# A change to a kernel

A Trainium2 kernel in raw Bass. Each change is traced through the code before it is run; then its result is given, and at the end why.

## The inputs

From the reference program:

~~~python
D_MODEL = 1024
BATCH = 1
SEQ = 512
DEPTH = 2
N_MIXERS = 2
N_MLA_LAYERS = (DEPTH + 1) // 2
N_DIL_LAYERS = DEPTH // 2
MLA_HEADS = 16
MLA_NOPE = 64
MLA_ROPE = 32
MLA_QK = MLA_NOPE + MLA_ROPE
MLA_V = 64
Q_LORA = 3 * D_MODEL // 8
KV_LORA = D_MODEL // 4
MLA_IN = Q_LORA + KV_LORA + MLA_ROPE
ROPE_THETA = 10000.0
Q_BLOCK = 128
DIL_GROUPS = ((128, 1), (512, 4), (2048, 16))
N_DIL_GROUPS = len(DIL_GROUPS)
DIL_HEADS = 16
DIL_HEAD_DIM = 64
DIL_IN = N_DIL_GROUPS * 3 * DIL_HEADS * DIL_HEAD_DIM
N_BUCKETS = 32
MAX_DISTANCE = 1024
D_FF = 4 * D_MODEL
N_MOD = 6
EPS = 1e-6
N_EVEN = (DEPTH + 1) // 2
N_ODD = DEPTH // 2
D_MIX = D_MODEL
A_DK = 128
A_DV = 128
A_WIDTH = D_MIX // 2
A_HEADS = A_WIDTH // A_DK
A_IN = 5 * A_WIDTH
HGRN_CHUNK = 32
B_DH = 64
B_WIDTH = D_MIX - A_WIDTH
B_HEADS = B_WIDTH // B_DH
DECAY_LORA = 64
AAA_LORA = 64
GATE_LORA = 128
B_SPLIT = (B_WIDTH, B_WIDTH, B_WIDTH, DECAY_LORA, DECAY_LORA, AAA_LORA, AAA_LORA, GATE_LORA)
B_IN = sum(B_SPLIT)
def setup_inputs(seed=0):
    out = dict(first_inputs(seed))
    for name, value in second_inputs(seed + 1).items():
        if name != "x":
            out[name + "_2"] = value
    return out
def setup_inputs(seed=0):
    import zlib
    import numpy as np
    out = dict(_drawn_inputs(seed))
    spreads = {}
    factors = {'norm_mix': 5.898,
     'mla_g_qa': 8.0,
     'mla_g_kva': 4.549,
     'mla_g_q': 8.0,
     'mla_g_k': 8.0,
     'dil_g_q': 8.0,
     'dil_g_k': 8.0,
     'final_g_2': 3.057}
    for name, (base, spread) in spreads.items():
        noise = np.random.default_rng([zlib.crc32(name.encode()), seed]).standard_normal(out[name].shape)
        drawn = base * np.exp(spread * noise) if base else spread * noise
        out[name] = jnp.asarray(drawn.astype(out[name].dtype))
    for name, factor in factors.items():
        out[name] = (out[name] * factor).astype(out[name].dtype)
    return out
~~~

## The kernel

This version passes the check below. Parts that the changes do not touch are left out, as marked.

~~~python
import math
from contextlib import ExitStack
from dataclasses import dataclass
import numpy as np
import concourse.bass as bass
from concourse import mybir
from concourse.alu_op_type import AluOpType as ALU
F32 = mybir.dt.float32
F32R = mybir.dt.float32r
I32 = mybir.dt.int32
ACT = mybir.ActivationFunctionType
AX = mybir.AxisListType
LN, EXP, SIGMOID = "natural_log", "exp_and_others", "sigmoid_and_others"
LN_EXP = "natural_log_exp_and_others"
P = 128
SEQ, D = 512, 1024
KT = D // P
TT = SEQ // P
# ... lines 19 to 36 left out
def piece_thresholds():
    nb = N_BUCKETS // 2
    exact = nb // 2
    first = list(range(exact))
# ... lines 41 to 57 left out
    same = (p // CHUNK) == (q // CHUNK)
# ... lines 59 to 91 left out
class Signals:
# ... lines 93 to 101 left out
    def at(self, name, n):
        return n + self.base[name]
# ... lines 104 to 107 left out
    def passed(self, **counts):
        for name, n in counts.items():
            self[name]
            self.base[name] += n
# ... lines 112 to 115 left out
class Kernel:
    def __init__(self, nc, ctx, ins, consts, out):
        self.nc, self.ctx, self.ins, self.consts, self.out = nc, ctx, ins, consts, out
        self.sg = Signals(nc, ctx)
        def sb(name, shape, dt=F32):
            return ctx.enter_context(nc.sbuf_tensor(name, shape, dt))
        self.xT = sb("xT", [P, KT, SEQ])
# ... lines 123 to 133 left out
        self.yT = sb("yT", [P, KT, SEQ])
# ... lines 135 to 142 left out
        self.gain = sb("gain", [P, KT])
        self.cond = sb("cond", [P, 2, KT])
        self.rs = sb("rs", [P, SEQ])
        self.eps = sb("eps", [P, 4])
        self.reset = sb("reset", [P, SEQ])
        self.tmp = sb("tmp", [P, 6, SEQ])
        self.ps = ctx.enter_context(nc.psum_tensor("ps", [P, 8, SEQ], F32))
# ... lines 150 to 161 left out
        at = self.pcol[name] + i
        return self.cols[:, at:at + n]
    def start(self):
        nc, sg, ins = self.nc, self.sg, self.ins
# ... lines 166 to 185 left out
        loads, at = [], 0
# ... lines 187 to 201 left out
        first = ("small", "ident", "ones")
        EARLY = 8
        PAIRS = 8
        tiles = [(g, p) for p in range(PAIRS) for g in (0, 1)] + [(2, p) for p in range(PAIRS)]
        width = lambda g: 8 * (256, P, 32)[g]
        chunks = lambda g: max(width(g) // 512, 1)
        before = lambda x: sum(chunks(g) for g, _ in tiles[:x])
# ... lines 209 to 218 left out
        with nc.Block() as block:
            @block.sync
            def _(sp):
                sp.dma_start(pos_i, ins["positions"][0:1, :].to_broadcast([P, SEQ])).then_inc(sg["pos_all"], 16)
# ... lines 223 to 247 left out
                sp.wait_ge(sg["const_in"], sg.at("const_in", 16 * (len(RESIDENT) - len(first))))
            @block.scalar
            def _(act):
                act.wait_ge(sg["rows_clear"], sg.at("rows_clear", 1))
                for dst, src in loads:
                    act.dma_start(dst, src).then_inc(sg["rows_in"], 16)
# ... lines 254 to 274 left out
                for k in range(KT):
                    act.wait_ge(sg["x_T"], sg.at("x_T", k + 1))
                    nc.scalar.activation(self.xT[:, k, :], self.ps[:, 6 + k % 2, :], ACT.Copy).then_inc(sg["xT_ready"], 1)
                for x in range(3, len(tiles)):
                    out(x)
                    if x - 3 < KT:
# ... lines 281 to 283 left out
                        nc.scalar.activation(self.tmp[:, k % 2, :], self.xT[:, k, :], ACT.Square).then_inc(sg["x_squared"], 1)
# ... lines 285 to 354 left out
            def _(pe):
# ... lines 356 to 383 left out
                    nc.tensor.transpose(self.ps[:, 6 + g % 2, 0:P], rows[:, g, :], self.c["ident"][:])\
# ... lines 385 to 402 left out
                        nc.tensor.matmul(self.ps[:, 7, :], self.c["ones"][:], self.tmp[:, k % 2, :], start=k == 0, stop=k == KT - 1)\
# ... lines 404 to 416 left out
                pe.sem_inc(sg["out_free"], KT)
        sg.passed(ada_sum=1)
        sg.over(cond=2, early_used=EARLY, early_out=1, **{f"early_in{n}": 16 * len(range(n, EARLY, SLOTS)) for n in range(SLOTS)},
                rows_clear=1, x_in=16, const_in=16 * (len(RESIDENT) - len(first)), rows_in=16 * n_loads, cols_ready=6, sig_c=2,
                rows_T=6, x_T=KT, xT_ready=KT, pos_all=16, small_in=16, table_clear=1, table_in=16 * 20, ident_in=32,
                points=len(tiles), padded=1, x_squared=KT, x_summed=KT,
                bias_full=before(len(tiles)), bias_copied=before(len(tiles)))
# ... lines 424 to 429 left out
    def load_unit(self, sp, n, s, parts):
        sg = self.sg
        sp.wait_ge(sg["w_split"], sg.at("w_split", n + 1))
        for dst, src in parts:
            sp.dma_start(dst, src).then_inc(sg[f"w_in{s}"], 16)
# ... lines 435 to 448 left out
    def round_unit(self, eng, copy, n, in_slot, s, parts=1):
        sg = self.sg
        eng.wait_ge(sg[f"w_in{s}"], sg.at(f"w_in{s}", in_slot * (16 * parts)))
# ... lines 452 to 461 left out
        sg = self.sg
# ... lines 463 to 479 left out
    def unit_by_pass(self, pe, u, out, freed):
        sg = self.sg
        for k in range(2):
            h = 2 * u + k
            pe.wait_ge(sg["shifted"], sg.at("shifted", h + 1 - KT))
            for b in range(TURN):
                if h == 0:
                    pe.wait_ge(sg["out_free"], sg.at("out_free", freed(b)))
# ... lines 488 to 503 left out
    def stream_products(self, pe, turns, normed=False):
        sg = self.sg
        def body(i, z):
            for u in range(UNITS):
# ... lines 508 to 513 left out
                for b in range(TURN):
                    if u == 0:
                        pe.wait_ge(sg["out_free"], sg.at("out_free", i * TURN + b + 1))
# ... lines 517 to 524 left out
    def stream_done(self, turns, parts=1, normed=False):
        n = UNITS * turns
        self.sg.passed(unit_done=n, w_in0=8 * n * parts, w_in1=8 * n * parts, w_hi=n, w_split=n,
                       out_full=(TURN - 1) * turns, out_free=TURN * turns)
# ... lines 529 to 535 left out
    def evacuate(self, eng, turns, op):
        def body(i, z):
            for b in range(TURN):
                self.out_ready(eng, i, b)
                op(i * TURN + b, self.ps[:, z * TURN + b, :]).then_inc(self.sg["out_free"], 1)
# ... lines 541 to 545 left out
    def ada_slot(self, layer, s, n):
        home = self.h_free if layer == 0 else self.yT
        return home[:].rearrange("p k s -> p (k s)")[:, s * 2048:s * 2048 + n]
    def ada_source(self, layer, k, lo, n):
        if layer < 2:
            return self.ins["ada_w"][layer, bass.ts(k, P), lo:lo + n]
        return self.ins["ada_w_2"][layer - 2, lo // (3 * D), bass.ts(k, P), lo % (3 * D):lo % (3 * D) + n]
    def ada_sums(self, pe, bank, first=0, end=48, layer=0, signal=True):
        acc = self.ada_acc(layer)
        for m in range(first, end):
            last = self.nc.tensor.matmul(self.ps[:, bank, m:m + 1], acc[:, m * P:(m + 1) * P], self.c["ones"][:, 0:1],
# ... lines 557 to 559 left out
    def ada_parts(self, pe, layer, first, bank):
        acc = self.ada_acc(layer)
        for c in range(4):
            last = self.nc.tensor.matmul(self.ps[32 * c:32 * c + 32, bank, :], self.c["ones"][:, 0:32],
                                         acc[:, first * P + SEQ * c:first * P + SEQ * (c + 1)], start=True, stop=True)
        return last
    def ada_turn(self, pe, copied, bank):
        for i in range(4):
            last = self.nc.tensor.transpose(self.ps[:, bank, i * P:(i + 1) * P], copied[:, i * P:(i + 1) * P], self.c["ident"][:])
        return last
    def ada_bias_turned(self, layer, bank, first):
        bias = self.col("ada_b", layer * 48, 48) if layer < 2 else self.col("ada_b_2", (layer - 2) * 48, 48)
        square = lambda x: x[:, first:first + 16].rearrange("p (c i) -> p c i", c=4)
        return self.nc.vector.tensor_tensor(square(self.mod[:, layer, :]),
                                            self.ps[:, bank, :].rearrange("p (i c r) -> p c i r", i=4, c=4)[:, :, :, 0],
                                            square(bias), ALU.add)
    def ada_bias(self, layer, bank, first=0, end=48):
        bias = self.col("ada_b", layer * 48, 48) if layer < 2 else self.col("ada_b_2", (layer - 2) * 48, 48)
        return self.nc.vector.tensor_tensor(self.mod[:, layer, first:end], self.ps[:, bank, first:end], bias[:, first:end], ALU.add)
    ADA_UNITS = [(k, 2048 * g) for g in range(3) for k in range(KT)]
    def ada_unit_load(self, sp, layer, n):
        k, lo = self.ADA_UNITS[n]
        if n >= 2:
            sp.wait_ge(self.sg["ada_used"], self.sg.at("ada_used", n - 1))
        for part in range(2 if layer >= 2 and lo < 3 * D < lo + 2048 else 1):
            if layer >= 2 and lo < 3 * D < lo + 2048:
                at, m = (lo, 3 * D - lo) if part == 0 else (3 * D, lo + 2048 - 3 * D)
            else:
                at, m = lo, 2048
            sp.dma_start(self.ada_slot(layer, n % 2, 2048)[:, at - lo:at - lo + m], self.ada_source(layer, k, at, m))\
                .then_inc(self.sg[f"ada_in{n % 2}"], 16)
    def ada_unit_add(self, v, layer, n):
        acc, b = self.ada_acc(layer), 0 if layer < 2 else 1
        k, lo = self.ADA_UNITS[n]
        loads = sum(16 * (2 if layer >= 2 and l < 3 * D < l + 2048 else 1) for _, l in self.ADA_UNITS[n % 2:n + 1:2])
        v.wait_ge(self.sg[f"ada_in{n % 2}"], self.sg.at(f"ada_in{n % 2}", loads))
        src, dst = self.ada_slot(layer, n % 2, 2048), acc[:, lo:lo + 2048]
        if k == 0:
            last = self.nc.vector.tensor_scalar(dst, src, self.cond[:, b, k:k + 1], None, ALU.mult)
        else:
            last = self.nc.vector.scalar_tensor_tensor(dst, src, self.cond[:, b, k:k + 1], dst, ALU.mult, ALU.add)
        last.then_inc(self.sg["ada_used"], 1)
        v.wait_ge(self.sg["ada_used"], self.sg.at("ada_used", n + 1))
    def ada_units_done(self, layer):
        loads = [sum(16 * (2 if layer >= 2 and l < 3 * D < l + 2048 else 1) for _, l in self.ADA_UNITS[s::2]) for s in range(2)]
        self.sg.passed(ada_used=24, ada_in0=loads[0], ada_in1=loads[1])
    def first_units(self, parts=1):
        unit = [lambda act, n=n: self.round_unit(act, self.act_copy, n, n // 2 + 1, n % 2, parts) for n in range(3)]
        return unit[:1], unit[1:2], {4: unit[2]}
    def norm_after(self, block, g, layer, sub, bank, split, ada=None, ahead=None, ada_more=None, lo=None, early=0):
        nc, sg = self.nc, self.sg
        shift = lambda k: self.mod[:, layer, 24 * sub + k:24 * sub + k + 1]
        dst = self.yT if split or layer is None else self.hT
# ... lines 613 to 620 stand in the diff
            begun, between, among = ahead or ([], [], {})
            def squares(first, end):
                for k in range(first, end):
                    act.wait_ge(sg["out_free"], sg.at("out_free", KT + k + 1))
                    nc.scalar.activation(self.yT[:, k, :], self.xT[:, k, :], ACT.Square).then_inc(sg["squares"], 1)
            nc.scalar.preload_act_table_set(LN_EXP)
            squares(0, early)
            for unit in begun:
                unit(act)
            squares(early, KT)
# ... lines 631 to 639 stand in the diff
                    nc.scalar.activation(self.h_hi[:, k, :] if split else dst[:, k, :], dst[:, k, :], ACT.Identity,
                                         bias=shift(k)).then_inc(sg["shifted"], 1)
                    if k in among:
                        among[k](act)
        def keep_clock(to, count):
            for _ in range(count):
                nc.tensor.matmul(self.ps[:, to % KT, 0:P], self.c["ones"][:], self.c["ident"][:], start=True, stop=True)
        @block.tensor
# ... lines 648 to 675 stand in the diff
                    for x in range(2):
                        self.ada_parts(pe, ada, 16 + 16 * x, (bank + KT - 2 + x) % KT).then_inc(sg["ada_later"], 1)
# ... lines 678 to 691 stand in the diff
                v.drain()
# ... lines 693 to 713 stand in the diff
        sg = self.sg
        act.wait_ge(sg["unit_done"], sg.at("unit_done", units - UNITS + 1 + 2))
        act.wait_ge(sg["made"], sg.at("made", r + 1))
        self.act_copy(self.h_hi[:, r, :], row).then_inc(sg["h_hi"], 1)
    def first_weights(self, act, r, units, parts):
        sg = self.sg
        act.wait_ge(sg[f"w_in{r}"], sg.at(f"w_in{r}", 16 * parts * (units // 2) + 16))
        act.wait_ge(sg["unit_done"], sg.at("unit_done", units + r + 1))
        self.act_copy(self.w_hi[:, r, :], self.w_raw[:, r, :]).then_inc(sg["w_hi"], 1)
    def first_rest(self, v, r, row):
        sg = self.sg
        v.wait_ge(sg["h_hi"], sg.at("h_hi", r + 1))
        self.nc.vector.tensor_tensor(self.h_lo[:, r, :], row, self.h_hi[:, r, :].bitcast(F32), ALU.subtract)\
            .then_inc(sg["h_lo"], 1)
    def project_back(self, block, W, rhs, n_in, layer, sub, first_bank=0, made=None, ada=None, tail=None, act_rows=0, dve_rows=0, ahead=KT):
        nc, sg = self.nc, self.sg
        src = W.rearrange("(k p) c -> k p c", p=P)
        per = n_in if n_in == KT else 2
        turns = n_in // per
        bank = lambda m: (m + first_bank) % KT
        def loop(eng, body, ends=False):
            if turns == 1:
                for j in range(per):
                    body(j, j == 0, j == per - 1, j, j // 2 + 1)
                return
            first = 1 if ends else 0
            if ends:
                for j in range(per):
                    body(j, j == 0, False, j, 1)
            with eng.Fori(first, turns - first) as i:
                for j in range(per):
                    body(i * per + j, False, False, j, i + 1)
# ... lines 746 to 749 left out
        def _(sp):
            if ada is None:
                loop(sp, lambda n, first, last, j, c: self.load_unit(sp, n, j % 2, [(self.w_raw[:, j % 2, :], src[n])]))
            else:
                done, count = ada.at, len(self.ADA_UNITS)
                for n in range(n_in):
                    self.load_unit(sp, n, n % 2, [(self.w_raw[:, n % 2, :], src[n])])
                    while (done - ada.at) * n_in < (count - ada.at) * (n + 1):
                        self.ada_unit_load(sp, ada.layer, done)
                        done += 1
        @block.scalar
        def _(act):
            def body(n, first, last, j, c):
                if isinstance(n, int) and n < act_rows:
                    return
                if tail is not None:
                    tail[0](act, n)
                self.round_unit(act, self.act_copy, n, c, j % 2)
                if made is not None and made(n, j) is not None:
# ... lines 769 to 772 left out
        def _(pool):
            loop(pool, lambda n, first, last, j, c: self.rest_unit(pool, n, j % 2))
        @block.tensor
        def _(pe):
            def body(n, first, last, j, c, begin=0, stop=KT):
                pe.wait_ge(sg["w_split"], sg.at("w_split", n + 1 + 2))
                pe.wait_ge(sg["h_lo"], sg.at("h_lo", n + 1))
                for m in range(begin, stop):
                    if first:
                        pe.wait_ge(sg["out_free"], sg.at("out_free", m + 1))
# ... lines 783 to 799 left out
        def _(v):
# ... lines 801 to 819 left out
            for m in range(KT):
# ... lines 821 to 824 left out
                nc.vector.scalar_tensor_tensor(
                    self.xT[:, m, :], self.ps[:, bank(m), :], self.mod[:, layer, m + 24 * sub + 16:m + 24 * sub + 17],
                    self.xT[:, m, :], ALU.mult, ALU.add).then_inc(sg["out_free"], 1)
        sg.passed(unit_done=n_in, w_in0=8 * n_in, w_in1=8 * n_in, w_hi=n_in, w_split=n_in, out_full=KT - 1,
                  h_hi=n_in, h_lo=n_in)
        if ada is not None:
            self.ada_units_done(ada.layer)
    def mlp(self, block, layer, ada):
        nc, sg = self.nc, self.sg
        tiles = D_FF // P
# ... lines 835 to 859 left out
        def _(v):
            def body(i, z, end=False):
                def square(b):
                    f = i * TURN + b
                    v.wait_ge(sg["out_free"], sg.at("out_free", KT + f + 1))
                    nc.vector.tensor_tensor(h1[:, f, :], h1[:, f, :], h1[:, f, :], ALU.mult).then_inc(sg["made"], 1)
                for b in range(TURN):
                    self.out_ready(v, i, b)
                    nc.vector.tensor_scalar(h1[:, i * TURN + b, :], self.ps[:, z * TURN + b, :], 0.0, None, ALU.max)\
                        .then_inc(sg["out_free"], 1)
# ... lines 870 to 882 left out
        self.stream_done(turns, normed=True)
        self.project_back(block, self.ins["mlp_w2"][layer], lambda k: h1[:, k, :], tiles, layer, 1,
                          TURN * (turns % 2), lambda n, j: sg.at("made", n + 1), ada, dve_rows=2)
        sg.passed(made=tiles)
    def finish(self, block, src):
        nc, sg = self.nc, self.sg
        xo = self.work(0, (TT, D))
        @block.tensor
        def _(pe):
            for t in range(TT):
                for half in range(2):
# ... lines 894 to 896 left out
                    if t == 0:
                        pe.wait_ge(sg["normed"], sg.at("normed", 4 * half + 4 - KT))
# ... lines 899 to 919 left out
    def mla(self, block, g, layer):
        nc, sg, ins = self.nc, self.sg, self.ins
        PAIRS, WQ, WK = HEADS // 2, 3 * 2 * P, 2 * P
        at = lambda n: self.at_big + 4 * n
# ... lines 924 to 939 left out
        sq_a, sq_b, spread = held[:, 4, :], held[:, 5, :], held[:, 6, :]
# ... lines 941 to 959 left out
        blk, ident, ones = self.c["blk64"], self.c["ident"][:], self.c["ones"]
# ... lines 961 to 965 left out
        def _(sp):
            def load(p):
# ... lines 968 to 973 left out
                for h in range(2):
                    src = w_qb[2 * p + h]
                    b = P + 64 * h
                    for dst, part in ((wq[:, :, 64 * h:64 * h + NOPE], src[:, :, 0:NOPE]),
# ... lines 978 to 981 left out
                        sp.dma_start(dst, part).then_inc(sg[f"head_w{s}"], 16)
# ... lines 983 to 986 left out
            sp.dma_start(pos_i, ins["positions"][0:1, :].to_broadcast([P, SEQ])).then_inc(sg["pos_in"], 16)
# ... lines 988 to 990 left out
            for dst, name in ((gq, "mla_g_q"), (gk, "mla_g_k")):
                col = ins[name].rearrange("a d -> d a")
                for h in range(2):
                    sp.dma_start(dst[64 * h:64 * h + 64, 0:1], col[0:NOPE]).then_inc(sg["mla_g"], 16)
                for q in range(4):
                    sp.dma_start(dst[32 * q:32 * q + 32, 1:2], col[NOPE:QK]).then_inc(sg["mla_g"], 16)
# ... lines 997 to 1008 left out
        def _(pe):
            pe.wait_ge(sg["mla_w_in"], sg.at("mla_w_in", 16 * KT))
            for k in range(KT):
                pe.wait_ge(sg["shifted"], sg.at("shifted", k + 1))
# ... lines 1013 to 1115 left out
            def spread_sums(p):
# ... lines 1117 to 1124 left out
                last.then_inc(sg["spread"], 1)
# ... lines 1126 to 1183 left out
        def _(act):
            for k in range(KT):
                act.wait_ge(sg["normed"], sg.at("normed", k + 1))
                nc.scalar.activation(self.hT[:, k, :], self.hT[:, k, :], ACT.Identity, bias=shift(k)).then_inc(sg["shifted"], 1)
# ... lines 1188 to 1202 left out
            for x in (1, 0):
                nc.scalar.activation(lat_rs[x], lat_rs[x], ACT.Exp, scale=-0.5).then_inc(sg["lat_rstd"], 1)
# ... lines 1205 to 1231 left out
            def key_roots(p):
# ... lines 1233 to 1238 left out
                nc.scalar.activation(rk, rk, ACT.Exp, scale=-0.5).then_inc(sg["rk"], 1)
# ... lines 1240 to 1245 left out
            def query_roots(p):
# ... lines 1247 to 1250 left out
                nc.scalar.activation(x, x, ACT.Exp, scale=-0.5).then_inc(sg["rq"], 1)
            def exps(n):
                p, t = divmod(n, TT)
                for h in range(2):
# ... lines 1255 to 1258 left out
                    nc.scalar.activation(prob[:, 2 * (n % 2) + h, :], self.ps[:, 2 + 2 * (n % 2) + h, :], ACT.Exp,
                                         bias=neg_max[:, s, c], scale=rq[:, s, c], accum_out=total[:, s, c])\
# ... lines 1261 to 1264 left out
            def spread_out(p):
                act.wait_ge(sg["spread"], sg.at("spread", p + 1))
                if p > 0:
                    act.wait_ge(sg["made"], sg.at("made", p))
                nc.scalar.activation(spread, self.ps[:, 0, :], ACT.Copy).then_inc(sg["spread_in"], 1)
# ... lines 1270 to 1307 left out
        def _(v):
            nc.vector.scalar_tensor_tensor(self.gain[:], self.mod[:, layer, 8:16], 1.0, g, ALU.add, ALU.mult)
            v.drain()
            for k in range(KT):
                nc.vector.scalar_tensor_tensor(self.hT[:, k, :], self.xT[:, k, :], self.gain[:, k:k + 1], self.rs[:],
                                               ALU.mult, ALU.mult).then_inc(sg["normed"], 1)
# ... lines 1314 to 1341 left out
            for x in (1, 0):
                a, b = LAT[x]
                v.wait_ge(sg["lat_rstd"], sg.at("lat_rstd", 2 - x))
                for m in range(a, b):
                    gain = self.col("mla_g_qa", m) if x == 0 else self.col("mla_g_kva", m - 3)
# ... lines 1347 to 1394 left out
            def squares(p):
# ... lines 1396 to 1409 left out
                nc.vector.tensor_copy(probT[:, 1, :], self.ps[:, 6, :]).then_inc(sg["turn_v"], 1)
# ... lines 1411 to 1413 left out
            def outs(p):
                v.wait_ge(sg["o_full"], sg.at("o_full", p + 1))
                v.wait_ge(sg["spread_in"], sg.at("spread_in", p + 1))
                nc.vector.tensor_tensor(self.hT[:, p, :], self.ps[:, 7, :], spread, ALU.mult).then_inc(sg["made"], 1)
            def late(k, part):
# ... lines 1419 to 1421 left out
                src, dst, cond = self.ada_slot(0, 1, 2048)[:, c], acc[:, 4096:6144][:, c], self.cond[:, 0, k:k + 1]
# ... lines 1423 to 1468 left out
        def _(pool):
# ... lines 1470 to 1477 left out
            def late(k):
                pool.wait_ge(sg["late_in0"], sg.at("late_in0", 16 * (k + 1)))
                cond = self.cond[:, 0, k:k + 1].to_broadcast([P, SEQ])
                parts = [slice(SEQ * x, SEQ * x + SEQ) for x in range(4)]
                src, dst = self.ada_slot(0, 0, 2048), acc[:, 2048:4096]
# ... lines 1483 to 1500 left out
        sg.passed(normed=KT, shifted=KT, ada_sum=2, scores=2 * STEPS,
                  probs=2 * STEPS)
        sg.over(lat_full=6, lat_sq=5, lat_sums=2, rope_in=1, krot=1, krot_in=1, lat_rstd=2, lat_in=5, lat_hi=5, lat_lo=5, v_full=8,
# ... lines 1504 to 1508 left out
                spread=PAIRS, spread_in=PAIRS, late_in0=16 * KT, late_in1=16 * KT, late_used0=KT, late_used1=KT)
        sg.passed(late_in=2, late_parts=2, late_out=2)
# ... lines 1511 to 1516 left out
    def dilated(self, block):
        nc, sg, ins = self.nc, self.sg, self.ins
# ... lines 1519 to 1524 left out
        bias = self.work(15360, (4, SEQ))
# ... lines 1526 to 1558 left out
        quarter = lambda w, n: w[:, n % 4 // 2, n % 2 * SEQ:(n % 2 + 1) * SEQ]
        PAIRS, SLOTS = HEADS // 2, 4
        SU = (2, 1, 1)
        per, wide, keys = (2, 4, 4), (2, 1, 1), (256, P, P)
# ... lines 1563 to 1596 left out
        def _(sp):
# ... lines 1598 to 1608 left out
            def load_bias(x):
# ... lines 1610 to 1614 left out
                for hh in range(2):
                    b = 2 * (x % 2) + hh
                    for y in range(per[g]):
                        t = u * per[g] + y
                        if g == 2:
                            o = slice(32 * y, 32 * y + 32)
                            v = self.bias_dram[2].rearrange("(t a) (h q) m k -> h a t (q m) k", q=4, a=4)
                            dst = bias[o, b, :].rearrange("p (t k) -> p t k", t=TT)[:, :, o]
                            src = v[2 * j + hh, y].rearrange("t p k -> p t k")
                        else:
                            v = self.bias_dram[g].rearrange("n (h q) m k -> h n (q m) k", q=4)
                            dst = bias[:, b, y * keys[g]:(y + 1) * keys[g]]
                            src = v[2 * j + hh, 4 * t:4 * t + 4]
                        sp.dma_start(dst, src).then_inc(sg[f"bias_in{b}"], 16)
# ... lines 1629 to 1708 left out
        def _(pe):
            ident, blk = self.c["ident"][:], self.c["blk64"][:]
# ... lines 1711 to 1758 left out
            def opening(x):
                n = [begin(kind, 0, 0, x) for kind in "kq"]
                for y in range(4):
                    k = 4 * x + y
                    hi, lo = ([quarter(w, m)[:, y * P:(y + 1) * P] for m in n] for w in (self.w_hi, self.w_lo))
                    pe.wait_ge(sg["shifted"], sg.at("shifted", k + 1 - KT))
# ... lines 1765 to 1856 left out
            def spread(x, what, count):
                pe.wait_ge(sg[what], sg.at(what, count))
                for t in range(TT):
                    last = nc.tensor.transpose(self.ps[:, 6, t * P:(t + 1) * P], x[:, t, :], ident)
                last.then_inc(sg["spread"], 1)
# ... lines 1862 to 1925 left out
        def _(act):
            at = [4]
            def round_to(end):
                for n in range(at[0], min(end, len(units))):
# ... lines 1930 to 1933 left out
                    nc.scalar.activation(quarter(self.w_hi, n), quarter(self.w_raw, n), ACT.Copy).then_inc(sg["w_hi"], 1)
                at[0] = max(at[0], end)
            def rows_hi(g, ks):
                r = DIL[g][1]
                act.wait_ge(sg["unit_done"], sg.at("unit_done", place[("q", g - 1, 7, 1)] + 3))
                for k in ks:
                    nc.scalar.activation(self.h_hi[:, k, :].rearrange("p (r l) -> p r l", r=r),
                                         self.yT[:, k, :].rearrange("p (l r) -> p r l", r=r), ACT.Identity,
                                         bias=shift(k)).then_inc(sg["h_hi"], 1)
# ... lines 1943 to 1951 left out
            def root(kind, p):
# ... lines 1953 to 1960 left out
                nc.scalar.activation(x, x, ACT.Exp, scale=-0.5).then_inc(sg[f"root_{kind}"], 1)
            def exps(g, j, u, hh):
# ... lines 1963 to 1966 left out
                for x in range(per[g]):
                    own, c = stat[g % 2][:, j // 4, u * per[g] + x], half_heads(j) + hh
                    last = nc.scalar.activation(prob[:, hh, x * K:(x + 1) * K], s_sb[:, hh, x * K:(x + 1) * K], ACT.Exp,
                                                bias=own[:, c:c + 1], accum_out=own[:, 8 + c:9 + c])
                last.then_inc(sg["probs"], 1)
            def fades(g, j):
# ... lines 1973 to 1976 left out
                if n > 0:
                    act.wait_ge(sg["spread"], sg.at("spread", n if g == 1 else 8 + 2 * j - 1 if j else 8))
                    act.wait_ge(sg["summed"], sg.at("summed", n))
                nc.scalar.activation(by_head(fade), to_width(lead), ACT.Exp).then_inc(sg["faded"], 1)
            def inverses(g, j):
# ... lines 1982 to 1984 left out
                if j > 0:
                    act.wait_ge(sg["spread"], sg.at("spread", 8 + 2 * j))
# ... lines 1987 to 2054 left out
        def _(v):
# ... lines 2056 to 2077 left out
            def centre(g, j, u, hh):
# ... lines 2079 to 2087 left out
                nc.vector.tensor_tensor(s_sb[:, hh, :], self.ps[:, 4 + hh, :], bias[:, b, :], ALU.add).then_inc(sg["added"], 1)
# ... lines 2089 to 2104 left out
            def sums(g, j):
# ... lines 2106 to 2119 left out
            def join(g, j):
                n = 8 * (g - 1) + j
                v.wait_ge(sg["spread"], sg.at("spread", n + 1 if g == 1 else 8 + 2 * j + 1))
# ... lines 2123 to 2131 left out
            def finished(j):
                v.wait_ge(sg["spread"], sg.at("spread", 8 + 2 * j + 2))
# ... lines 2134 to 2141 left out
            def hand_over(g, a):
# ... lines 2143 to 2147 left out
                if g == 0:
                    dst, src = in_order.rearrange("p (r l) -> p l r", r=4), src.rearrange("p (l r) -> p l r", r=4)
                else:
                    dst, src = in_order.rearrange("p (b r l) -> p r l b", b=4, r=4), src.rearrange("p (r l b) -> p r l b", r=4, b=4)
                nc.vector.tensor_copy(dst, src).then_inc(sg["ordered"], 1)
# ... lines 2153 to 2191 left out
            for p in range(24):
# ... lines 2193 to 2198 left out
                def clear():
                    if su(g, j, 0) in (22, 23):
                        b = 2 * (su(g, j, 0) % 2)
                        nc.vector.memset(bias[:, b:b + 2, :], NEG).then_inc(sg["bias_clear"], 1)
# ... lines 2203 to 2251 left out
            for m in range(KT):
# ... lines 2253 to 2256 left out
                nc.vector.scalar_tensor_tensor(self.xT[:, m, :], self.ps[:, OUT_BANK[m], :], self.mod[:, 1, m + 16:m + 17],
                                               self.xT[:, m, :], ALU.mult, ALU.add).then_inc(sg["out_free"], 1)
        n = len(units)
        sg.passed(unit_done=n, w_in0=16 * len(units[0::4]), w_in1=16 * len(units[1::4]), w_hi=n, w_split=n,
                  h_split=24, h_hi=16 + KT, h_lo=KT, ada_sum=3, out_full=6, made=KT)
        sg.over(raw_q=24, raw_k=24, sq_q=24, sq_k=24, ss_q=24, ss_k=24, root_q=24, root_k=24, ready_q=24, ready_k=24,
                scores=32, added=64, maxed=64, probs=64, probs_T=64, probsT_in=64, pv=32, v_out=12, v_ready=6, o_out=8,
                stats_T=4, ordered=4, handed=4, prev_in=4, spread=24, joined=16, joined_o=16, lead=16, faded=16, summed=16,
                inverted=8, inv_wide=8, dil_g=192, bias_stored0=16 * 12, bias_stored1=16 * 12, bias_masked=48, bias_clear=2,
                w_in2=16 * len(units[2::4]), w_in3=16 * len(units[3::4]),
                **{f"bias_in{b}": bias_needed(31 if b >= 2 else 30, 0) for b in range(4)})
    def dil_gains(self):
        return self.small[:, 116:122].rearrange("p (g a) -> p g a", a=2)
    def conv_ffn(self, block, layer, ada=None):
        nc, sg, ins = self.nc, self.sg, self.ins
# ... lines 2272 to 2301 left out
        def _(v):
            def body(i, z):
                for b in range(2):
# ... lines 2305 to 2314 left out
                    nc.vector.scalar_tensor_tensor(conv[:, b, :SEQ - 1], u[:, 1:], w(2, f), conv[:, b, :SEQ - 1],
                                                   ALU.mult, ALU.add).then_inc(sg["out_free"], 1)
                    v.drain()
                    v.sem_inc(sg["convolved"], 1)
                for b in range(2):
# ... lines 2320 to 2323 left out
                    nc.vector.tensor_tensor(act_T[:, i * 2 + b, :], conv[:, b, :], self.ps[:, z * TURN + 2 + b, :], ALU.mult)\
                        .then_inc(sg["out_free"], 1)
# ... lines 2326 to 2358 left out
        self.stream_done(TURNS, parts=2, normed=True)
        sg.passed(convolved=FT2, gate_sig=FT2)
        self.project_back(block, ins["ffn_w_down_2"][l], lambda k: act_T[:, k, :], FT2, layer, 1, TURN * (TURNS % 2),
                          lambda n, j: sg.at("made", n + 1), ada, act_rows=2, dve_rows=2, ahead=6)
        sg.passed(made=FT2)
    def fourier_conv(self, block):
        nc, sg, ins = self.nc, self.sg, self.ins
# ... lines 2366 to 2375 left out
        rstd, ada_copy = self.rs[:], self.work(0, (2, SEQ))
# ... lines 2377 to 2445 left out
                last = nc.tensor.matmul(self.ps[:, 4, :], self.c["ones"][:], acc[:, c, :], start=(c == 0), stop=(c == CT - 1))
# ... lines 2447 to 2449 left out
                last = nc.tensor.matmul(self.ps[:, 5, :], self.c["ones"][:], sq[:, c, :], start=(c == 0), stop=(c == CT - 1))
# ... lines 2451 to 2457 left out
        def _(act):
# ... lines 2459 to 2478 left out
            for g in range(4):
# ... lines 2480 to 2485 left out
                nc.scalar.activation(self.yT[:, g, :], self.ps[:, 6 + g % 2, :], ACT.Copy).then_inc(sg["four_out"], 1)
# ... lines 2487 to 2527 left out
        sg.passed(unit_done=n, w_in0=8 * n, w_in1=8 * n, w_hi=n, w_split=n, out_full=3 * (TURN - 1), h_split=KT, ada_sum=2)
# ... lines 2529 to 2555 left out
        sg.passed(made=CT)
        sg.passed(ada_parts=2, ada_copied=2)
        sg.over(ada_rest=1, dft_in=48, rows_end=1, gate_in=CT, dft_rows=4, spec_full=4, diag_in=CT * ON_PE, wide_in=CT, taps_full=CT, spec_in=4,
                four_full=4, four_out=4, conv_done=CT, cv_sums=1, cv_sq=CT, cv_var=1, cv_rstd=1, centred=CT, cv_normed=CT, ln_sig=CT)
    def round_quarter(self, act, n):
        sg = self.sg
        quarter = lambda w: w[:, n % 4 // 2, n % 2 * SEQ:(n % 2 + 1) * SEQ]
# ... lines 2563 to 2565 left out
    def first_quarters(self):
        quarter = [lambda act, n=n: self.round_quarter(act, n) for n in range(4)]
        return quarter[:2], quarter[2:], {}
    def recurrent(self, block):
        nc, sg, ins = self.nc, self.sg, self.ins
# ... lines 2571 to 2574 left out
        quarter = lambda w, n: w[:, n % 4 // 2, n % 2 * SEQ:(n % 2 + 1) * SEQ]
        p_out = self.work(0, (16, SEQ))
        at = 16 * SEQ
# ... lines 2578 to 2601 left out
        tiles = head_tiles(0) + [t for some in period_tiles for t in some]
        columns = {"q": lambda h: h, "f": lambda h, d: 4 + 4 * d + h, "g": lambda h: 16 + h, "r": lambda m: 19 + m}
# ... lines 2604 to 2638 left out
        def _(pe):
            at = [0]
            ident = self.c["ident"][:]
# ... lines 2642 to 3073 left out
        sg.passed(unit_done=N, w_in0=16 * len(range(0, N, 4)), w_in1=16 * len(range(1, N, 4)), w_hi=N, w_split=N, h_split=KT, ada_sum=2, mix_in=0)
        sg.over(w_in2=16 * len(range(2, N, 4)), w_in3=16 * len(range(3, N, 4)), f_sig=2 * HN, q_in=HN, g_in=HN, g_sig=HN,
                f_in=2 * HN, lf_in=2 * HN, cum_in=2 * HN, exped=2 * HN, keys=2 * HN, ket=2 * HN, ket_in=2 * HN,
                score=2 * HN, masked=2 * HN, ds=2 * HN, states=2 * HN, o_full=HN, scaled=HN, o_turned=HN, rstd=HN, y_out=HN,
                gamma_c=1, gamma_e=1, ada_later=2)
        sg.passed(ada_copied=2)
    def rwkv_turn0(self):
        at = 16 * SEQ
# ... lines 3082 to 3086 left out
    def rwkv(self, block):
# ... lines 3088 to 3126 left out
        quarter = lambda w, n: w[:, n % 4 // 2, n % 2 * SEQ:(n % 2 + 1) * SEQ]
# ... lines 3128 to 3170 left out
        def _(pe):
            ident, blk = self.c["ident"][:], self.c["blk64"][:]
# ... lines 3173 to 3256 left out
            def power(n, s, hh):
# ... lines 3258 to 3265 left out
                squares = self.ps[:, 4 + hh, 0:3 * P].rearrange("p (x b t) -> p x b t", x=3, b=4)
# ... lines 3267 to 3495 left out
        def _(act):
# ... lines 3497 to 3547 left out
            for n in range(TURNS):
# ... lines 3549 to 3556 left out
                def token(x, at):
                    dst, src = tokens[x]
# ... lines 3559 to 3633 left out
        def _(v):
            tt, stt = nc.vector.tensor_tensor, nc.vector.scalar_tensor_tensor
            tb = lambda d: TOT[d].unsqueeze(2).to_broadcast([P, NCH, CHUNK])
            def sums(m):
# ... lines 3638 to 3881 left out
~~~

## The check

Each version is built for the chip and then run in the instruction-level simulator with its race detector on. The run must end, and the outputs must be finite and agree with the reference within bounds. A version can fail by a data race, a semaphore race, a deadlock, NaN or inf, wrong values, a read of memory that it has not written, or a refusal by the build. The simulator fills memory that was never written with NaN and refuses most reads of bytes that still belong to an earlier tile.

## Change 1, to the kernel above

~~~diff
--- before.py
+++ after.py
@@ -613,8 +613,11 @@
         if layer is None:
             dst = self.hT
         gain = g if layer is None else self.gain
-        ada_bank = (bank + 2) % KT
+        ada_bank, rs_bank = (bank + 2) % KT, (bank + 5) % KT
         ada_copy = self.tmp[:, 5, :]
+        quarters = [slice(P * c, P * c + P) for c in range(4)]
+        groups = [slice(32 * c, 32 * c + 32) for c in range(4)]
+        rs = self.ps[:, rs_bank, :]
         lo = self.h_lo if lo is None else lo
         @block.scalar
         def _(act):
@@ -631,9 +634,9 @@
             for unit in between:
                 unit(act)
             act.wait_ge(sg["sums"], sg.at("sums", 1))
-            nc.scalar.activation(self.rs[:], self.ps[:, (bank + 1) % KT, :], ACT.Ln, scale=1.0 / D, bias=self.eps[:, 0:1])
+            nc.scalar.activation(self.rs[:, 0:P], self.ps[:, bank, 0:P], ACT.Ln, scale=1.0 / D, bias=self.eps[:, 0:1])
             act.drain()
-            nc.scalar.activation(self.rs[:], self.rs[:], ACT.Exp, scale=-0.5).then_inc(sg["rstd"], 1)
+            nc.scalar.activation(self.rs[:, 0:P], self.rs[:, 0:P], ACT.Exp, scale=-0.5).then_inc(sg["rstd"], 1)
             if layer is not None:
                 for k in range(KT):
                     act.wait_ge(sg["normed"], sg.at("normed", k + 1))
@@ -648,28 +651,33 @@
         def _(pe):
             def part(k):
                 pe.wait_ge(sg["squares"], sg.at("squares", k + 1))
-                q = slice(32 * (k % 4), 32 * (k % 4) + 32)
-                return nc.tensor.matmul(self.ps[q, bank, :], self.c["ones"][:, 0:32], self.yT[:, k, :],
-                                        start=k < 4, stop=k >= 3)
+                for group, quarter in zip(groups, quarters):
+                    last = nc.tensor.matmul(self.ps[group, bank, 0:P], self.c["ones"][:, 0:32], self.yT[:, k, quarter],
+                                            start=k == 0, stop=k == KT - 1)
+                return last
+            def spread():
+                pe.wait_ge(sg["rstd"], sg.at("rstd", 1))
+                for group, quarter in zip(groups, quarters):
+                    first = self.c["ident"][group, group.start:group.start + 1].to_broadcast([32, P])
+                    last = nc.tensor.matmul(rs[:, quarter], first, self.rs[group, 0:P], start=True, stop=True)
+                last.then_inc(sg["rs_full"], 1)
             for k in range(4):
                 part(k)
             if ada is not None:
                 pe.wait_ge(sg["out_free"], sg.at("out_free", KT + 3))
                 pe.wait_ge(sg["ada_acc"], sg.at("ada_acc", 1))
                 self.ada_parts(pe, ada, 0, ada_bank).then_inc(sg["ada_parts"], 1)
-            for k in range(4, KT - 1):
+            for k in range(4, KT):
                 last = part(k)
-            last.then_inc(sg["parts"], 1)
-            pe.wait_ge(sg["squares"], sg.at("squares", KT))
-            nc.tensor.matmul(self.ps[:, (bank + 1) % KT, :], self.c["ones"][:], self.yT[:, KT - 1, :], start=True, stop=False)
-            pe.wait_ge(sg["parts_in"], sg.at("parts_in", 1))
-            nc.tensor.matmul(self.ps[:, (bank + 1) % KT, :], self.c["ones"][:], self.yT[:, 0, :],
-                             start=False, stop=True).then_inc(sg["sums"], 1)
+            last.then_inc(sg["sums"], 1)
             if ada is None:
-                keep_clock(bank, 7)
+                keep_clock(bank + 1, 3)
+                spread()
+                keep_clock(bank + 1, 6)
             else:
                 pe.wait_ge(sg["ada_copied"], sg.at("ada_copied", 1))
                 self.ada_turn(pe, ada_copy, ada_bank).then_inc(sg["ada_sum"], 1)
+                spread()
                 if ada_more is not None:
                     pe.wait_ge(sg["out_free"], sg.at("out_free", 2 * KT))
                 if ada_more == "parts":
@@ -678,14 +686,12 @@
                 elif ada_more is not None:
                     self.ada_sums(pe, (bank + KT - 2) % KT, *ada_more, ada)
                 else:
-                    keep_clock(bank, 4)
+                    keep_clock(bank + 1, 4)
         @block.vector
         def _(v):
             if ada is not None:
                 v.wait_ge(sg["ada_parts"], sg.at("ada_parts", 1))
                 nc.vector.tensor_copy(ada_copy, self.ps[:, ada_bank, :]).then_inc(sg["ada_copied"], 1)
-            v.wait_ge(sg["parts"], sg.at("parts", 1))
-            nc.vector.tensor_scalar(self.yT[:, 0, :], self.ps[:, bank, :], 1.0 / 32, None, ALU.mult).then_inc(sg["parts_in"], 1)
             if ada is not None:
                 v.wait_ge(sg["ada_sum"], sg.at("ada_sum", 1))
                 self.ada_bias_turned(ada, ada_bank, 0)
@@ -693,21 +699,21 @@
             if layer is not None:
                 nc.vector.scalar_tensor_tensor(self.gain[:], self.mod[:, layer, 24 * sub + 8:24 * sub + 16],
                                                1.0, g, ALU.add, ALU.mult)
-            v.wait_ge(sg["rstd"], sg.at("rstd", 1))
             v.drain()
+            v.wait_ge(sg["rs_full"], sg.at("rs_full", 1))
             def rest(k):
                 v.wait_ge(sg["shifted"], sg.at("shifted", k + 1))
                 nc.vector.scalar_tensor_tensor(lo[:, k, :], dst[:, k, :], shift(k),
                                                self.h_hi[:, k, :].bitcast(F32), ALU.add, ALU.subtract)\
                     .then_inc(sg["h_split"], 1)
             for k in range(KT):
-                nc.vector.scalar_tensor_tensor(dst[:, k, :], self.xT[:, k, :], gain[:, k:k + 1], self.rs[:],
+                nc.vector.scalar_tensor_tensor(dst[:, k, :], self.xT[:, k, :], gain[:, k:k + 1], rs,
                                                ALU.mult, ALU.mult).then_inc(sg["normed"], 1)
                 if split and k >= 1:
                     rest(k - 1)
             if split:
                 rest(KT - 1)
-        sg.passed(squares=KT, parts=1, parts_in=1, sums=1, rstd=1, normed=KT, shifted=0 if layer is None else KT, out_free=KT)
+        sg.passed(squares=KT, sums=1, rstd=1, rs_full=1, normed=KT, shifted=0 if layer is None else KT, out_free=KT)
         if ada is not None:
             sg.passed(ada_sum=1, ada_acc=1, ada_parts=1, ada_copied=1)
     def first_high(self, act, r, units, row):
~~~

### Trace

1. Hunks in order.
   - Setup: adds `rs_bank = (bank + 5) % KT`, four column slices of 128 (`quarters`), four partition slices of 32 (`groups`), and `rs`, a full PSUM bank [128, 512].
   - Scalar: Ln now reads `ps[:, bank, 0:P]` and writes `self.rs[:, 0:P]`. Exp runs in place on 128 columns and increments `rstd`.
   - Tensor, `part(k)`: four matmuls per k, each 32 output partitions by 128 columns, in bank `bank`.
   - Tensor, `spread()`: four matmuls with 32-row operands into `rs`, then `rs_full`. The two matmuls into bank+1 and the wait on `parts_in` go. `keep_clock` moves to bank+1.
   - Vector: the `parts` wait, the scaled copy into `yT[:, 0]` and the `parts_in` increment go. The wait on `rstd` becomes one on `rs_full`, after the drain. The norm reads `rs` from PSUM.
   - Counts: `parts` and `parts_in` leave, `rs_full=1` enters.

2. Does the partial sum come out right? For k=0, c=0 the matmul is `ones[:, 0:32]` against `yT[:, 0, 0:128]` into partitions 0:32. For c=3 it is `yT[:, 0, 384:512]` into 96:128. `start=k == 0` clears bits per bank and quadrant, as the Trainium skill's PSUM page states, so group 1's start leaves group 0's bits alone. The middle trip k=4 adds with start False. The last trip is k=7 with stop True. Each group then holds the complete sum over 1024 values of its quarter, replicated on 32 partitions. The old factor 1/32 corrected for re-summing replicated partials, and no such re-summing remains. The scale `1.0 / D` therefore still fits.

3. Is `sums` raised only when everything is complete? `last` is group 3 of k=7, the final matmul of that chain. The TensorE page says matmuls complete in program order, so one increment covers the four groups. ACT waits for `sums` at 1, reads columns 0:128 on all 128 partitions (all written), drains, then runs Exp in place. The drain closes the same-engine read-after-write.

4. Does the spread compute the wanted value? For c=2, `first` is `ident[64:96, 64:65]` broadcast to [32, 128]. Row 64 holds 1 and rows 65 to 95 hold 0. The product is `self.rs[64, 0:128]` on all 128 output partitions, put in columns 256:384. The zero rows multiply finite values because all of rs[:, 0:P] was just written. Both operands start at the same partition. The values are right in all four quarters. Each start=True clears the bits of the bank again, but nothing accumulates there, and data survives a clearing of bits.

5. May these four matmuls overlap? Their contraction rows are 0:32, 32:64, 64:96 and 96:128, which are four row tiles. Each writes all 128 partitions of the one bank `rs_bank`. Between the four matmuls the loop has no wait; the only wait is on `rstd` before the first. The tiling section of the TensorE page says matmuls on distinct row groups run concurrently, starting about 4 ns apart. The PSUM page says different row tiles may not access one bank at the same time and that software must synchronise them. It records a collision error for two row tiles in one bank × quadrant at four or more fp32 columns, and here there are 128. Disjoint columns do not excuse it, since the collision goes by bank and quadrant. Completion in order does not separate overlapping streams either. No line closes this question.

6. Contrast with `part`: its four groups are column tiles (M=32, K=128) writing separate quadrants of one bank. The PSUM page allows different column tiles into disjoint partitions of one bank. That place is sound.

7. Is `rs_bank` free when spread writes? `squares` k=5 waited for `out_free` at KT+6, and spread runs after all eight squares, through `sums` and `rstd`. If the previous evacuation starts at `bank`, bank+5 has been read. With bank=0 the banks are 0 for sums, 2 for ada, 5 for rs, 6 and 7 for ada_more, and 1 for keep_clock. All are distinct inside this function.

8. Is `rs_bank` protected until the eighth norm read? `sg.passed(... out_free=KT)` hands on credits raised by the earlier evacuation, before the norm reads PSUM. In `stream_products` unit 0 waits `out_free` at `i * TURN + b + 1`, which those credits already meet for the first two turns. After the mlp, turns = 32/4 = 8, so first_bank is 0. If the caller passes the same bank, rs_bank is 5. A following stream's first turn uses banks 0 to 3, and its second follows all eight rows, so bank 5 would be safe. With bank=4, rs_bank is 1, and unit 0 could write bank 1 after row 0 is ready while `rs` is still read for rows 1 to 7. The calls with their banks, `OUT_BANK` and `opening`'s banks are left out, so this stays a possibility.

9. Operands of the norm: `dst = (xT * gain) * rs` has one SBUF tensor, one PSUM tensor and a pointer scalar. One PSUM tensor input is legal for VectorE. `gain` is written before `v.drain()`, which closes that read.

10. Do the waits form a cycle? The chain is squares, sums, rstd, rs_full, normed, shifted. In the ada branch PE waits for `ada_copied`, whose producer waits only for `ada_parts`, already issued. DVE's `ada_sum` wait precedes `rs_full`, and PE issues `ada_turn` before `spread()`. There is no cycle. With `parts` and `parts_in` gone, both their increments and waits are gone in the shown lines. `rs_full` is raised once and passed once.

11. Is `self.rs` reused safely? Only 128 columns are refreshed. The shown mla norm takes its rs from `start`, not from this function. A later Exp here follows the earlier spread through rs_full and normed. Readers in left-out lines cannot be judged.

12. Weighing: arithmetic, counts and operand legality hold. The strongest fault is step 5, four unsynchronised row tiles streaming into one PSUM bank, present at every call. Step 8 adds a possible unordered PE write against the vector read of `rs`. Both are of the same class. What remains uncertain is whether the simulator models row-tile overlap and whether any caller has the bad bank. The forecast is a PSUM bank conflict reported as a race.

Verdict before the run: it fails with a data race (chance of passing: 42 in 100).

### Result

The version failed with a data race.

~~~text
PsumBankConflict: PSUM bank conflict (core 0): PE WRITE(ps) and the earlier PE WRITE(ps) both use PSUM bank 5, partitions 0-31, and nothing orders them: the earlier instruction is PE instruction #1557 and engine PE is only synchronized with PE instructions through #1553. PSUM collision: two Tensor Engine matmuls from different row tiles (stationary operands at SBUF partitions 0 and 32, tiling mode 32x128) write the same PSUM bank quadrant (partitions 0-127 and 0-127) without ordering. The PE array runs different row tiles of one tiling mode concurrently; on trn2 this is NRT error 1004 (PSUM_COLLISION) at 4 or more fp32 columns per matmul and silently wrong sums at 1-2 columns.
Prior Instruction I-4191 :  PE Matmult wait:S[turn_v]>=33 out=[dt.float32@ps_set+2560:[[4096, 128], [1, 128]]] in=[dt.float32@rs_set:[[512, 32], [1, 128]], dt.float32@c_ident_set:[[128, 32], [0, 128]]] start_tensor_calc=True stop_tensor_calc=True tile_size=(32, 128) tile_position=(0, 0) 
Current Instruction I-4192 :  PE Matmult out=[dt.float32@ps_set+2688:[[4096, 128], [1, 128]]] in=[dt.float32@rs_set+16384:[[512, 32], [1, 128]], dt.float32@c_ident_set+4128:[[128, 32], [0, 128]]] start_tensor_calc=True stop_tensor_calc=True tile_size=(32, 128) tile_position=(32, 0) 
~~~

## Trying a fix

Step 5 found this. I-4191 and I-4192 are `spread()`'s first two matmuls, stationary partitions 0 and 32, columns 0 and 128 of bank 5. Instead, each matmul must contract all 128 partitions, choosing row 32c by its identity column, keeping one bank and `part` unchanged.

~~~diff
--- before.py
+++ after.py
@@ -659,6 +659,6 @@
                 pe.wait_ge(sg["rstd"], sg.at("rstd", 1))
                 for group, quarter in zip(groups, quarters):
-                    first = self.c["ident"][group, group.start:group.start + 1].to_broadcast([32, P])
-                    last = nc.tensor.matmul(rs[:, quarter], first, self.rs[group, 0:P], start=True, stop=True)
+                    first = self.c["ident"][:, group.start:group.start + 1].to_broadcast([P, P])
+                    last = nc.tensor.matmul(rs[:, quarter], first, self.rs[:, 0:P], start=True, stop=True)
                 last.then_inc(sg["rs_full"], 1)
             for k in range(4):
~~~

All four matmuls now use the full array, so no two row tiles remain. Column 32c of `ident` selects row 32c of `self.rs[:, 0:P]`; the other 127 rows are finite and meet zeros. Counts and space are unchanged. The main remaining risk is step 8: a caller left out may give a bank whose `rs_bank` the following stream overwrites while the norm still reads it. Chance of passing: 77 in 100.

The patched version failed with a data race.

~~~text
PsumBankConflict: PSUM bank conflict (core 0): PE WRITE(ps) and the earlier DVE READ(ps) both use PSUM bank 5, partitions 0-31, and nothing orders them: the earlier instruction is DVE instruction #1212 and engine PE is only synchronized with DVE instructions through #1209. Two engines may not access one 2048-byte PSUM bank within the same 32-partition quadrant at the same time, reads included and whether or not their bytes overlap (here partitions 0-127 on DVE and 0-127 on PE): the bank is one single-ported RAM per partition and the hardware does not arbitrate. On trn2 the NEFF runs to completion and NRT reports TRAINIUM_NC_ERROR_TYPE_PSUM_COLLISION (NRT_EXEC_COMPLETED_WITH_ERR, code 1004), a colliding read can return corrupted data and a colliding Activation or DVE write is mostly dropped; measured for every pairing of a PE write, an Activation read or write and a DVE read or write in one block, clean across quadrants and across banks. Order the two with a semaphore wait, or put them on different banks. (neuron-cc's scheduler fences such pairs, in a pass concourse does not run; Tile
~~~

### A second try, on top of the first

The run shows the row-tile fault gone and a second fault, which it hid. A DVE read, instruction #1212, is followed by a PE write to bank 5, while PE is synchronized with DVE only through #1209. The message is cut before the instructions, so the call is unnamed; likely it is step 8's case. The norm reads `rs` eight times, but `unit_by_pass` starts after row `h`'s `shifted`, and `out_free` holds credits from before the norm. Change 1's `rs` operand set this off. Waiting for all `normed` on PE would likely deadlock: `among[4]` likely needs an earlier unit's PE work, and the interleaved `rest` waits hold back later norms. The repair must instead end PSUM reads before the first `normed`: copy the spread once into `self.rs`.

~~~diff
--- before.py
+++ after.py
@@ -700,6 +700,7 @@
                 nc.vector.scalar_tensor_tensor(self.gain[:], self.mod[:, layer, 24 * sub + 8:24 * sub + 16],
                                                1.0, g, ALU.add, ALU.mult)
+            v.wait_ge(sg["rs_full"], sg.at("rs_full", 1))
+            nc.vector.tensor_copy(self.rs[:], rs)
             v.drain()
-            v.wait_ge(sg["rs_full"], sg.at("rs_full", 1))
             def rest(k):
                 v.wait_ge(sg["shifted"], sg.at("shifted", k + 1))
@@ -708,5 +709,5 @@
                     .then_inc(sg["h_split"], 1)
             for k in range(KT):
-                nc.vector.scalar_tensor_tensor(dst[:, k, :], self.xT[:, k, :], gain[:, k:k + 1], rs,
+                nc.vector.scalar_tensor_tensor(dst[:, k, :], self.xT[:, k, :], gain[:, k:k + 1], self.rs[:],
                                                ALU.mult, ALU.mult).then_inc(sg["normed"], 1)
                 if split and k >= 1:
~~~

The only DVE read of `rs_bank` here now completes before `normed` rises, so PE work behind the first `shifted` or `normed` follows it. `rs_full` orders the copy after the spread has read `self.rs`, and the drain covers both the copy and `gain`. Counts and allocations stay the same. The remaining risk is a left-out PE line that writes this bank without such a wait, or another fault hidden so far. Chance of passing: 82 in 100.

The patched version passed the check.

The last run confirms that both conflicts are gone; the patched version was not run on a chip. The patch cures them, keeping the 128-column Ln and Exp and the early start of later matmuls, but gives up the norm's direct PSUM read for a copy. Both tries say "must" too strongly: separate banks would also part the row tiles, and another `rs_bank` could avoid the follower. The second conflict's caller and the deadlock are guesses at left-out lines.

## Why change 1 failed

Two rules of the PSUM page decide the case. Matmuls of different row tiles of one tiling mode must not write one bank × quadrant unordered, whatever their columns. No two engines may use one bank × quadrant at the same time, reads included.

Before the change neither was broken in these lines. Each matmul of the sums contracted all 128 partitions, so there was one row tile. The norm read `self.rs` in SBUF, so the following PE work needed no wait for the norm's later rows.

Change 1's `spread()` fills one bank from four row tiles with no wait between them. The norm then reads its operand from that bank, and no added wait holds the bank's next writer until the last of these reads. `normed` and `shifted` count rows, so the first row already lets PE work behind them go on, while the vector engine still reads `rs` for the later rows. `out_free` does not count these reads at all.

A run on a chip can go wrong: the page measured error 1004 for row tiles at 4 or more columns, and these have 128; colliding reads mostly get wrong data.

The trace in hindsight. The forecast was right. Step 5 decided the first run, and step 6 rightly set the column tiles of `part` apart. The result settles the doubt in step 12 whether the simulator models row-tile overlap.

Step 8 saw the second fault's kind, a PE write against the vector read of `rs`, but left it as a possibility. The second run reports such a pair. Its bank is 5, which step 8 calls safe for a stream after `bank` 0. That argument covers `stream_products` alone, and the message does not name the call, so the caller stays open.

Steps 8 and 11 lean on unprinted lines. Step 8's "turns = 32/4 = 8" needs the value of `TURN` and the mlp's turn count, and step 11's source of the mla norm's `rs` is not shown. In the patched version step 8's question falls away for PE work behind the first `shifted` or `normed`, since `rs` is copied to SBUF before them.

To carry over. When a change cuts a matmul's contraction into operand slices that start at different partitions, check that matmuls from different row tiles of one tiling mode do not write one PSUM bank × quadrant, or are ordered by a wait or an explicit drain; disjoint columns do not separate them. When it moves an operand from SBUF to PSUM, check that the next access by another engine to the same bank × quadrant, a read included, waits for the last read and not only the first.
